# Evacuation of the partial w_in sums in the opening phase: scratch ring, engine split, and the hand-over of that scratch to the first norm statistics

A Trainium2 kernel in raw Bass, reviewed for correctness before it was run.

## The reference

~~~python
import math
import jax
import jax.numpy as jnp
from jax import lax
import numpy as np
import jax, jax.numpy as jnp
D_MODEL = 2048
BATCH = 1
SEQ = 256
DEPTH = 1
MLA_HEADS = 8
QK_NOPE = 128
QK_ROPE = 64
V_HEAD = 128
Q_LORA = 512
KV_LORA = 512
ROPE_THETA = 10000.0
Q_BLOCK = 128
GDN_HEADS = 8
GDN_DK = 128
GDN_DV = 128
CONV_WIDTH = 4
CHUNK = 64
GDN_QK = GDN_HEADS * GDN_DK
GDN_V = GDN_HEADS * GDN_DV
CONV_CH = 2 * GDN_QK + GDN_V
D_FF = ((8 * D_MODEL // 3 + 255) // 256) * 256
EPS = 1e-6
IN_SIZES = (Q_LORA, KV_LORA, QK_ROPE, GDN_QK, GDN_QK, GDN_V, GDN_V, GDN_HEADS, GDN_HEADS, 2 * D_MODEL)
IN_WIDTH = Q_LORA + KV_LORA + QK_ROPE + 2 * GDN_QK + 2 * GDN_V + 2 * GDN_HEADS + 2 * D_MODEL
def _rmsnorm(x, w):
    xf = x.astype(jnp.float32)
    y = xf * lax.rsqrt(jnp.mean(xf * xf, axis=-1, keepdims=True) + EPS)
    return (y * w.astype(jnp.float32)).astype(x.dtype)
def _split_cols(p):
    outs, off = [], 0
    for n in IN_SIZES:
        outs.append(p[..., off:off + n])
        off += n
    return outs
def _rope_tables(positions):
    inv_freq = 1.0 / (ROPE_THETA ** (jnp.arange(0, QK_ROPE, 2, dtype=jnp.float32) / QK_ROPE))
    ang = positions.astype(jnp.float32)[..., None] * inv_freq
    return jnp.cos(ang), jnp.sin(ang)
def _rope(x, cos, sin):
    xf = x.astype(jnp.float32)
    x1, x2 = jnp.split(xf, 2, axis=-1)
    return jnp.concatenate([x1 * cos - x2 * sin, x2 * cos + x1 * sin], axis=-1).astype(x.dtype)
def _mla_branch(c_q, c_kv, k_pe, q_norm, kv_norm, w_uq, w_ukv, cos, sin):
    B, T, _ = c_q.shape
    q = (_rmsnorm(c_q, q_norm) @ w_uq).reshape(B, T, MLA_HEADS, QK_NOPE + QK_ROPE)
    q_nope, q_pe = q[..., :QK_NOPE], q[..., QK_NOPE:]
    q_pe = _rope(q_pe, cos[:, :, None, :], sin[:, :, None, :])
    kv = (_rmsnorm(c_kv, kv_norm) @ w_ukv).reshape(B, T, MLA_HEADS, QK_NOPE + V_HEAD)
    k_nope, v = kv[..., :QK_NOPE], kv[..., QK_NOPE:]
    k_pe = _rope(k_pe, cos, sin)
    scale = (QK_NOPE + QK_ROPE) ** -0.5
    outs = []
    for i in range(T // Q_BLOCK):
        q0, k_end = i * Q_BLOCK, (i + 1) * Q_BLOCK
        s = (jnp.einsum('bqhd,bkhd->bhqk', q_nope[:, q0:k_end], k_nope[:, :k_end])
             + jnp.einsum('bqhr,bkr->bhqk', q_pe[:, q0:k_end], k_pe[:, :k_end]))
        s = s.astype(jnp.float32) * scale
        mask = jnp.arange(k_end)[None, :] <= (q0 + jnp.arange(Q_BLOCK))[:, None]
        p = jax.nn.softmax(jnp.where(mask, s, -jnp.inf), axis=-1).astype(v.dtype)
        outs.append(jnp.einsum('bhqk,bkhd->bqhd', p, v[:, :k_end]))
    return jnp.concatenate(outs, axis=1).reshape(B, T, MLA_HEADS * V_HEAD)
def _causal_conv_silu(u, w):
    kern = w[:, None, :].astype(u.dtype)
    y = lax.conv_general_dilated(u, kern, window_strides=(1,), padding=[(CONV_WIDTH - 1, 0)],
                                 dimension_numbers=('NWC', 'WIO', 'NWC'),
                                 feature_group_count=u.shape[-1])
    return jax.nn.silu(y)
def _l2norm(x):
    xf = x.astype(jnp.float32)
    return xf * lax.rsqrt(jnp.sum(xf * xf, axis=-1, keepdims=True) + EPS)
def _gated_delta_chunked(q, k, v, beta, g):
    B, T, H, DK = q.shape
    DV = v.shape[-1]
    N = T // CHUNK
    to_chunks = lambda a: a.reshape(B, N, CHUNK, H, -1).transpose(0, 3, 1, 2, 4)
    q, k, v = to_chunks(q), to_chunks(k), to_chunks(v)
    beta = beta.reshape(B, N, CHUNK, H).transpose(0, 3, 1, 2)
    g = g.reshape(B, N, CHUNK, H).transpose(0, 3, 1, 2)
    G = jnp.cumsum(g, axis=-1)
    idx = jnp.arange(CHUNK)
    lower = idx[:, None] >= idx[None, :]
    strict = idx[:, None] > idx[None, :]
    diff = G[..., :, None] - G[..., None, :]
    decay = jnp.where(lower, jnp.exp(jnp.where(lower, diff, 0.0)), 0.0)
    kb = k * beta[..., None]
    Lmat = jnp.where(strict, jnp.einsum('bhncd,bhnsd->bhncs', kb, k) * decay, 0.0)
    A = Lmat + jnp.eye(CHUNK, dtype=jnp.float32)
    rhs = jnp.concatenate([v * beta[..., None], kb * jnp.exp(G)[..., None]], axis=-1)
    sol = lax.linalg.triangular_solve(A, rhs, left_side=True, lower=True, unit_diagonal=True)
    u, w = sol[..., :DV], sol[..., DV:]
    attn = jnp.where(lower, jnp.einsum('bhncd,bhnsd->bhncs', q, k) * decay, 0.0)
    def step(S, inp):
        q_c, k_c, u_c, w_c, G_c, a_c = inp
        v_new = u_c - jnp.einsum('bhcd,bhde->bhce', w_c, S)
        o = (jnp.einsum('bhcd,bhde->bhce', q_c * jnp.exp(G_c)[..., None], S)
             + jnp.einsum('bhcs,bhse->bhce', a_c, v_new))
        G_last = G_c[..., -1]
        k_dec = k_c * jnp.exp(G_last[..., None] - G_c)[..., None]
        S = S * jnp.exp(G_last)[..., None, None] + jnp.einsum('bhcd,bhce->bhde', k_dec, v_new)
        return S, o
    xs = tuple(jnp.moveaxis(a, 2, 0) for a in (q, k, u, w, G, attn))
    S0 = jnp.zeros((B, H, DK, DV), jnp.float32)
    _, o = lax.scan(step, S0, xs)
    return o.transpose(1, 0, 3, 2, 4).reshape(B, T, H, DV)
def _gdn_branch(qkv, z, b_logit, a_logit, conv_w, A_log, dt_bias, gdn_norm):
    B, T, _ = qkv.shape
    dtype = qkv.dtype
    qkv = _causal_conv_silu(qkv, conv_w)
    q = _l2norm(qkv[..., :GDN_QK].reshape(B, T, GDN_HEADS, GDN_DK)) * (GDN_DK ** -0.5)
    k = _l2norm(qkv[..., GDN_QK:2 * GDN_QK].reshape(B, T, GDN_HEADS, GDN_DK))
    v = qkv[..., 2 * GDN_QK:].reshape(B, T, GDN_HEADS, GDN_DV).astype(jnp.float32)
    beta = jax.nn.sigmoid(b_logit.astype(jnp.float32))
    g = -jnp.exp(A_log.astype(jnp.float32)) * jax.nn.softplus(a_logit.astype(jnp.float32) + dt_bias.astype(jnp.float32))
    o = _gated_delta_chunked(q, k, v, beta, g)
    o = o * lax.rsqrt(jnp.mean(o * o, axis=-1, keepdims=True) + EPS) * gdn_norm.astype(jnp.float32)
    o = o * jax.nn.silu(z.reshape(B, T, GDN_HEADS, GDN_DV).astype(jnp.float32))
    return o.reshape(B, T, GDN_V).astype(dtype)
def first_inputs(seed: int = 0) -> dict:
    key = jax.random.key(seed)
    ks = jax.random.split(key, 24)
    L, D = DEPTH, D_MODEL
    f32 = jnp.float32
    def nrm(k, shape, fan_in, gain=1.0):
        return gain * fan_in ** -0.5 * jax.random.normal(k, shape, f32)
    def gain(k, shape):
        return 1.0 + 0.02 * jax.random.normal(k, shape, f32)
    x = jax.random.normal(ks[0], (BATCH, SEQ, D), f32)
    c = jax.random.normal(ks[1], (BATCH, D), f32)
    positions = (jnp.arange(SEQ, dtype=jnp.int32)[None, :]
                 + jax.random.randint(ks[2], (BATCH, 1), 0, 1024, dtype=jnp.int32))
    dt = jnp.exp(jax.random.uniform(ks[15], (L, GDN_HEADS), f32, math.log(1e-3), math.log(1e-1)))
    return {
        'x': x,
        'c': c,
        'positions': positions,
        'w_ada': nrm(ks[3], (L, D, 6 * D), D, 0.5),
        'b_ada': 0.01 * jax.random.normal(ks[4], (L, 6 * D), f32),
        'norm_mix': gain(ks[5], (L, D)),
        'norm_ffn': gain(ks[6], (L, D)),
        'w_in': nrm(ks[7], (L, D, IN_WIDTH), D),
        'q_a_norm': gain(ks[8], (L, Q_LORA)),
        'kv_a_norm': gain(ks[9], (L, KV_LORA)),
        'w_uq': nrm(ks[10], (L, Q_LORA, MLA_HEADS * (QK_NOPE + QK_ROPE)), Q_LORA),
        'w_ukv': nrm(ks[11], (L, KV_LORA, MLA_HEADS * (QK_NOPE + V_HEAD)), KV_LORA),
        'w_o_mla': nrm(ks[12], (L, MLA_HEADS * V_HEAD, D), MLA_HEADS * V_HEAD),
        'conv_w': nrm(ks[13], (L, CONV_WIDTH, CONV_CH), CONV_WIDTH),
        'A_log': jnp.log(jax.random.uniform(ks[14], (L, GDN_HEADS), f32, 1.0, 16.0)),
        'dt_bias': dt + jnp.log(-jnp.expm1(-dt)),
        'gdn_norm': gain(ks[16], (L, GDN_DV)),
        'w_o_gdn': nrm(ks[17], (L, GDN_V, D), GDN_V),
        'w_o': nrm(ks[18], (L, D, D), D),
        'w_gate_up': nrm(ks[19], (L, D, 2 * D_FF), D),
        'w_down': nrm(ks[20], (L, D_FF, D), D_FF),
        'final_norm': gain(ks[21], (D,)),
    }
def first_block(x, c, positions, w_ada, b_ada, norm_mix, norm_ffn, w_in, q_a_norm, kv_a_norm,
              w_uq, w_ukv, w_o_mla, conv_w, A_log, dt_bias, gdn_norm, w_o_gdn, w_o,
              w_gate_up, w_down, final_norm):
    cos, sin = _rope_tables(positions)
    c_act = jax.nn.silu(c)
    for l in range(DEPTH):
        mod = c_act @ w_ada[l] + b_ada[l]
        sh_a, sc_a, gt_a, sh_f, sc_f, gt_f = [m[:, None, :] for m in jnp.split(mod, 6, axis=-1)]
        h = _rmsnorm(x, norm_mix[l]) * (1.0 + sc_a) + sh_a
        p = h @ w_in[l]
        c_q, c_kv, k_pe, q_g, k_g, v_g, z, b_logit, a_logit, gate_logits = _split_cols(p)
        y_a = _mla_branch(c_q, c_kv, k_pe, q_a_norm[l], kv_a_norm[l], w_uq[l], w_ukv[l], cos, sin) @ w_o_mla[l]
        qkv = jnp.concatenate([q_g, k_g, v_g], axis=-1)
        y_b = _gdn_branch(qkv, z, b_logit, a_logit, conv_w[l], A_log[l], dt_bias[l], gdn_norm[l]) @ w_o_gdn[l]
        g_a, g_b = jnp.split(jax.nn.sigmoid(gate_logits), 2, axis=-1)
        mix = (g_a * y_a + g_b * y_b) @ w_o[l]
        x = x + gt_a * mix
        h = _rmsnorm(x, norm_ffn[l]) * (1.0 + sc_f) + sh_f
        gate, up = jnp.split(h @ w_gate_up[l], 2, axis=-1)
        x = x + gt_f * ((jax.nn.silu(gate) * up) @ w_down[l])
    return _rmsnorm(x, final_norm)
GRID_W = 64
MIX_WIDTH = D_MODEL
CONV_WIDTH_2 = MIX_WIDTH // 2
NA_HEADS = 16
NA_HEAD_DIM = (MIX_WIDTH - CONV_WIDTH_2) // NA_HEADS
NA_WIDTH = NA_HEADS * NA_HEAD_DIM
CONV_KERNEL = 31
WIN_ROWS_MAX = 8
WIN_COLS = 16
D_FF_2 = 4 * D_MODEL
IN_COLS = 2 * CONV_WIDTH_2 + 3 * NA_WIDTH
RMS_EPS = 1e-6
LN_EPS = 1e-5
NEG_INF = -1e30
def rms_norm(x, g):
    xf = x.astype(jnp.float32)
    y = xf * lax.rsqrt(jnp.mean(xf * xf, axis=-1, keepdims=True) + RMS_EPS)
    return (y * g.astype(jnp.float32)).astype(x.dtype)
def layer_norm(x, g, b):
    xf = x.astype(jnp.float32)
    mu = jnp.mean(xf, axis=-1, keepdims=True)
    xc = xf - mu
    var = jnp.mean(xc * xc, axis=-1, keepdims=True)
    y = xc * lax.rsqrt(var + LN_EPS) * g.astype(jnp.float32) + b.astype(jnp.float32)
    return y.astype(x.dtype)
def conformer_conv_group(a, gate, w_dw, b_dw, ln_g, ln_b):
    u = a * jax.nn.sigmoid(gate)
    u = lax.conv_general_dilated(
        u, w_dw[:, None, :].astype(u.dtype),
        window_strides=(1,),
        padding=[(CONV_KERNEL // 2, CONV_KERNEL // 2)],
        dimension_numbers=("NWC", "WIO", "NWC"),
        feature_group_count=CONV_WIDTH_2,
    ) + b_dw.astype(u.dtype)
    return jax.nn.silu(layer_norm(u, ln_g, ln_b))
def neighbourhood_attention_group(q, k, v, rpb):
    B, T, _ = q.shape
    rows = T // GRID_W
    kr = min(WIN_ROWS_MAX, rows)
    r = np.arange(rows)
    c = np.arange(GRID_W)
    row_start = np.clip(r - kr // 2, 0, rows - kr)
    row_idx = row_start[:, None] + np.arange(kr)[None, :]
    col_start = np.clip(c - WIN_COLS // 2, 0, GRID_W - WIN_COLS)
    col_mask = (c[None, :] >= col_start[:, None]) & (c[None, :] < col_start[:, None] + WIN_COLS)
    dr = row_idx - r[:, None] + (WIN_ROWS_MAX - 1)
    dc = np.clip(c[None, :] - c[:, None], -(WIN_COLS - 1), WIN_COLS - 1) + (WIN_COLS - 1)
    bias = rpb[:, dr[:, None, :, None], dc[None, :, None, :]].astype(jnp.float32)
    def to_grid(t):
        return t.reshape(B, rows, GRID_W, NA_HEADS, NA_HEAD_DIM)
    qg, kg, vg = to_grid(q), to_grid(k), to_grid(v)
    k_rows = kg[:, row_idx]
    v_rows = vg[:, row_idx]
    s = jnp.einsum("brwhd,brkvhd->bhrwkv", qg, k_rows,
                   preferred_element_type=jnp.float32) * (NA_HEAD_DIM ** -0.5)
    s = jnp.where(col_mask[:, None, :], s + bias, NEG_INF)
    p = jax.nn.softmax(s.reshape(B, NA_HEADS, rows, GRID_W, kr * GRID_W), axis=-1)
    p = p.reshape(s.shape).astype(v.dtype)
    o = jnp.einsum("bhrwkv,brkvhd->brwhd", p, v_rows)
    return o.reshape(B, T, NA_WIDTH)
def second_inputs(seed: int = 0) -> dict:
    key = jax.random.key(seed)
    ks = jax.random.split(key, 16)
    f32 = jnp.float32
    x = jax.random.normal(ks[0], (BATCH, SEQ, D_MODEL), f32)
    w_in = jax.random.normal(ks[1], (DEPTH, D_MODEL, IN_COLS), f32) * D_MODEL ** -0.5
    w_dw = jax.random.normal(ks[2], (DEPTH, CONV_KERNEL, CONV_WIDTH_2), f32) * CONV_KERNEL ** -0.5
    b_dw = jax.random.normal(ks[3], (DEPTH, CONV_WIDTH_2), f32) * 0.01
    conv_ln_g = 1.0 + 0.05 * jax.random.normal(ks[4], (DEPTH, CONV_WIDTH_2), f32)
    conv_ln_b = 0.01 * jax.random.normal(ks[5], (DEPTH, CONV_WIDTH_2), f32)
    rpb = 0.02 * jax.random.normal(ks[6], (DEPTH, NA_HEADS, 2 * WIN_ROWS_MAX - 1, 2 * WIN_COLS - 1), f32)
    w_out = jax.random.normal(ks[7], (DEPTH, MIX_WIDTH, D_MODEL), f32) * MIX_WIDTH ** -0.5
    w_up = jax.random.normal(ks[8], (DEPTH, D_MODEL, D_FF_2), f32) * D_MODEL ** -0.5
    w_down = jax.random.normal(ks[9], (DEPTH, D_FF_2, D_MODEL), f32) * D_FF_2 ** -0.5
    pre_mix_g = 1.0 + 0.05 * jax.random.normal(ks[10], (DEPTH, D_MODEL), f32)
    post_mix_g = 1.0 + 0.05 * jax.random.normal(ks[11], (DEPTH, D_MODEL), f32)
    pre_mlp_g = 1.0 + 0.05 * jax.random.normal(ks[12], (DEPTH, D_MODEL), f32)
    post_mlp_g = 1.0 + 0.05 * jax.random.normal(ks[13], (DEPTH, D_MODEL), f32)
    return {"x": x, "w_in": w_in, "w_dw": w_dw, "b_dw": b_dw, "conv_ln_g": conv_ln_g,
            "conv_ln_b": conv_ln_b, "rpb": rpb, "w_out": w_out, "w_up": w_up, "w_down": w_down,
            "pre_mix_g": pre_mix_g, "post_mix_g": post_mix_g, "pre_mlp_g": pre_mlp_g,
            "post_mlp_g": post_mlp_g}
def second_block(x, w_in, w_dw, b_dw, conv_ln_g, conv_ln_b, rpb, w_out, w_up, w_down,
              pre_mix_g, post_mix_g, pre_mlp_g, post_mlp_g):
    splits = [CONV_WIDTH_2, 2 * CONV_WIDTH_2, 2 * CONV_WIDTH_2 + NA_WIDTH, 2 * CONV_WIDTH_2 + 2 * NA_WIDTH]
    for l in range(DEPTH):
        h = rms_norm(x, pre_mix_g[l])
        proj = h @ w_in[l]
        a, gate, q, k, v = jnp.split(proj, splits, axis=-1)
        yc = conformer_conv_group(a, gate, w_dw[l], b_dw[l], conv_ln_g[l], conv_ln_b[l])
        ya = neighbourhood_attention_group(q, k, v, rpb[l])
        mix = jnp.concatenate([yc, ya], axis=-1) @ w_out[l]
        x = x + rms_norm(mix, post_mix_g[l])
        h = rms_norm(x, pre_mlp_g[l])
        f = jnp.square(jax.nn.relu(h @ w_up[l])) @ w_down[l]
        x = x + rms_norm(f, post_mlp_g[l])
    return x
def setup_inputs(seed=0):
    out = dict(first_inputs(seed))
    for name, value in second_inputs(seed + 1).items():
        if name != "x":
            out[name + "_2"] = value
    return out
def reference(
    x, c, positions, w_ada, b_ada, norm_mix, norm_ffn, w_in, q_a_norm, kv_a_norm, w_uq, w_ukv,
    w_o_mla, conv_w, A_log, dt_bias, gdn_norm, w_o_gdn, w_o, w_gate_up, w_down, final_norm,
    w_in_2, w_dw_2, b_dw_2, conv_ln_g_2, conv_ln_b_2, rpb_2, w_out_2, w_up_2, w_down_2,
    pre_mix_g_2, post_mix_g_2, pre_mlp_g_2, post_mlp_g_2,
):
    x = first_block(
        x, c, positions, w_ada, b_ada, norm_mix, norm_ffn, w_in, q_a_norm, kv_a_norm, w_uq,
        w_ukv, w_o_mla, conv_w, A_log, dt_bias, gdn_norm, w_o_gdn, w_o, w_gate_up, w_down,
        final_norm,
    )
    return second_block(
        x, w_in_2, w_dw_2, b_dw_2, conv_ln_g_2, conv_ln_b_2, rpb_2, w_out_2, w_up_2, w_down_2,
        pre_mix_g_2, post_mix_g_2, pre_mlp_g_2, post_mlp_g_2,
    )
_drawn_inputs = setup_inputs
def setup_inputs(seed=0):
    import zlib
    import numpy as np
    out = dict(_drawn_inputs(seed))
    spreads = {}
    factors = {'b_ada': 4.874,
     'norm_mix': 8.0,
     'norm_ffn': 8.0,
     'q_a_norm': 8.0,
     'kv_a_norm': 8.0,
     'gdn_norm': 8.0,
     'b_dw_2': 4.215,
     'conv_ln_b_2': 7.949,
     'rpb_2': 8.0}
    for name, (base, spread) in spreads.items():
        noise = np.random.default_rng([zlib.crc32(name.encode()), seed]).standard_normal(out[name].shape)
        drawn = base * np.exp(spread * noise) if base else spread * noise
        out[name] = jnp.asarray(drawn.astype(out[name].dtype))
    for name, factor in factors.items():
        out[name] = (out[name] * factor).astype(out[name].dtype)
    return out
~~~

## The kernel before

This version passed the check below.

Parts that the change does not touch are left out, as marked.

~~~python
import numpy as np
import concourse.bass as bass
from concourse import mybir
from contextlib import ExitStack
T = 256
NRAW, NEARLY, NHL = 5, 8, 3
LAG, EVLAG, AHEAD = 3, 4, 2
N_TILES = 6864
N_ADA = 192
WOUT_ORDER = [8, 9, 10, 11, 12, 0, 1, 2, 3, 4, 5, 6, 7, 13, 14, 15]
GROUPS = 4
ERA = 17
HAND = 4
TAPS = 4
LAST_ROWS = [(0, 4), (4, 8), (8, 12), (12, 14), (14, 16)]
COLS = {}
_n = 0
for _name, _w in (("c", 16), ("b_ada", 96), ("norm_mix", 16), ("norm_ffn", 16), ("q_a_norm", 4), ("kv_a_norm", 4),
                  ("conv_w", 96), ("gdn_norm", 1), ("final_norm", 16), ("pre_mix", 16), ("post_mix", 16),
                  ("pre_mlp", 16), ("post_mlp", 16), ("w_dw", 248), ("b_dw", 8), ("ln_g", 8), ("ln_b", 8),
                  ("A_log", 8), ("dt_bias", 8), ("eps", 2)):
    COLS[_name] = (_n, _w)
    _n += _w
NCOLS = _n
CONSTS = {}
# ... lines 26 to 30 left out
NCONST = _n
# ... lines 32 to 70 left out
class Walk:
    def __init__(self, mine):
        self.mine = mine
        self.count = {}
        self.tile = 0
        self.pending = []
        self.busy = []
    def do(self, step, sem, *a, n=1, **k):
        at = self.count.get(sem, 0)
        self.count[sem] = at + n
        if step in self.mine:
            self.mine[step](*a, **(dict(k, at=at) if n > 1 else k))
        return (sem, at + n)
    def load(self, step, sem, *a, **k):
        at = self.count.get(sem, 0)
        self.count[sem] = at + 16
        if step in self.mine:
            self.mine[step](*a, **k)
        return (sem, at + 16)
    def now(self):
        return [(s, n) for s, n in self.count.items() if s in SIGNALS]
    def later(self, gen, lag=0, gap=LAG):
        self.pending.append([self.tile + lag, gen, gap])
# ... lines 94 to 115 left out
    def run_pending(self):
        while self.pending:
            self.force()
class Ring:
    def __init__(self, walk, items, free=None):
        self.walk, self.items = walk, items
# ... lines 122 to 128 left out
    def release(self, i, *signals):
        self.free[i] = list(signals)
        assert i not in self.idle
        self.idle.append(i)
def run(gen):
    for _ in gen:
        pass
# ... lines 136 to 153 left out
SIGNALS = ("tile", "hi", "lo", "ada", "mod_p", "mod_v", "pre_a", "pre_v", "ev_a", "ev_v", "ev_g", "ev_p",
           "st_a", "st_v", "st_g", "st_p", "ad_v", "l2_a", "l2_v", "l2_p", "gd_p", "gd_a", "gd_v", "at_p", "at_a",
           "at_v", "at_g", "cv_a", "cv_v", "cv_p", "spin")
LOADS = tuple(f"raw{i}" for i in range(NRAW + NEARLY)) + tuple(f"bias{i}" for i in range(4)) + ("cols", "consts", "x", "pos", "x2", "out")
def program(nc, xT, pos, cols_d, consts_d, wada, wst, bias_d, out, log):
# ... lines 159 to 161 left out
    ALU = mybir.AluOpType
    ACT = mybir.ActivationFunctionType
    AX = mybir.AxisListType.X
    add, sub, mult = ALU.add, ALU.subtract, ALU.mult
    ctx = ExitStack()
    with ctx:
        def sb(name, shape, dt=f32):
            return ctx.enter_context(nc.sbuf_tensor(name, shape, dt))
        RAW = sb("RAW", [128, NRAW, 1024])
        HI = sb("HI", [128, NHL, 1024], f32r)
        LO = sb("LO", [128, NHL, 1024], f32r)
        H1 = sb("H1", [128, 16, 512], f32r)
        h2_at = nc.sbuf_base
        H2 = sb("H2", [128, 16, 512], f32r)
        GBT = nc.alloc_sbuf_tensor_at("GBT", [128, 16, 256], f32, offset=h2_at)
        EARLY = nc.alloc_sbuf_tensor_at("EARLY", [128, NEARLY, 1024], f32, offset=h2_at)
        CO = sb("CO", [128, NCOLS])
        CN = sb("CN", [128, NCONST])
        MOD = sb("MOD", [128, 96])
        SC = sb("SC", [128, 256])
        TV = sb("TV", [128, 4, 256])
        TE = sb("TE", [128, 3, 256])
        RS = sb("RS", [128, 3, 256])
        SQ = sb("SQ", [128, 2, 256])
        ADA = sb("ADA", [128, 1024])
        X = sb("X", [128, 16, 256])
        B1 = sb("B1", [128, 24, 256])
        B2 = sb("B2", [128, 24, 256])
        B3 = sb("B3", [128, 8, 256])
        BANK = [ctx.enter_context(nc.psum_tensor(f"BK{i}", [128, 512], f32)) for i in range(8)]
        S = {n: ctx.enter_context(nc.semaphore("s_" + n)) for n in SIGNALS + LOADS}
# ... lines 193 to 213 left out
        PI = B3[:, 1, :].bitcast(i32)
        KPE, COS, SIN, F, Q = (B3[:, i, :] for i in (0, 2, 3, 4, 5))
        BA, GS = B3[:, 4, :], B3[:, 5, :]
        def gs(o, w=16):
            return GS[:, o:o + w]
        BA_T, BETA, SPX, SPE, GG, GC, GL, BG, DK = (gs(0, 32), gs(32), gs(48), gs(64), gs(80), gs(96), gs(112), gs(128), gs(144))
        EA = GS[:, 160:168]
        KBG, KDEC, VB, AT, LT, CT, MM_, MT = (pair(X, 2 * i) for i in range(8))
        SS, DD, EG, QG, UU = pair(B2, 16), pair(B2, 18), pair(B2, 20), pair(B2, 22), pair(B3, 6)
        SM = SC[:, 64:256]
        FP = SC[:, 48:64]
        RQ, RV = SC[:, 0:2], SC[:, 2:4]
        R12, R1, ACC2 = B3[:, 0, :], B3[:, 1, :], B3[:, 2, :]
        UP = B1[:, 0:9, :].rearrange("p a t -> p (a t)")[:, 0:8 * 286].rearrange("p (j n) -> p j n", j=8)
        CA = [B1[:, 9 + j, :] for j in range(8)]
        BB = [B2[:, 13 + i, :] for i in range(4)]
        MEAN = B2[:, 17, :]
        Y = [B2[:, i, :] for i in range(16)]
        Z = [B1[:, i, :] for i in (8, 9, 10, 11, 16, 17, 18, 19)]
        YA = [B2[:, i, :] for i in range(16)]
        GB = [GBT[:, i, :] for i in range(16)]
        ACC = (ADA[:, :], B2[:, 20:24, :].rearrange("p a t -> p (a t)"))
        PIF = 3.1415925
# ... lines 237 to 271 left out
        def tensor(e):
            q = Engine(e, S)
            def tile(u, i, bk, H, k, wide, second, first, last, lo, h, free):
                q.wait_ge(lo, h, free)
                hh = HI[:, u % NHL, i * 128:i * 128 + 128]
# ... lines 277 to 280 left out
                elif wide:
                    e.matmul(bk[:, :], hh, H[:, k, :], start=first, stop=False, skip_group_check=True)
                    e.matmul(bk[:, 256:512], ll, H[:, k, 0:256], start=False, stop=last, skip_group_check=True).then_inc(S["tile"], 1)
                else:
                    e.matmul(bk[:, 0:256], hh, H[:, k, 0:256], start=first, stop=False, skip_group_check=True)
                    e.matmul(bk[:, 0:256], hh, H[:, k, 256:512], start=False, stop=False, skip_group_check=True)
                    e.matmul(bk[:, 0:256], ll, H[:, k, 0:256], start=False, stop=last, skip_group_check=True).then_inc(S["tile"], 1)
            def mod_sum(bk, acc, summed, free, consts):
# ... lines 289 to 291 left out
                r.then_inc(S["mod_p"], 1)
            def stat_add(bk, t, first, last, square, free):
                q.wait_ge(square, free)
                e.matmul(bk[:, 0:256], cn("ones"), t, start=first, stop=last).then_inc(S["st_p"], 1)
            def stat_sum(bk, tail, squares, free):
                q.wait_ge(squares, free)
                r = e.matmul(bk[:, 0:256], cn("ones"), SQ[:, 0, :], start=True, stop=tail is None)
                if tail:
                    q.wait_ge(tail)
                    r = e.matmul(bk[:, 0:256], cn("ones"), SQ[:, 1, :], start=False, stop=True)
                r.then_inc(S["st_p"], 1)
            def spin(bk, n, free):
# ... lines 304 to 318 left out
            def cumulate(bk, gates, free):
                q.wait_ge(gates, free)
                e.matmul(bk[:, 0:16], cn("tri"), GG, start=True, stop=True)
                e.matmul(bk[:, 16:32], cn("ch"), GG, start=True, stop=True).then_inc(S["l2_p"], 1)
            def row_sum(bk, n, t, first, last, square, free):
                q.wait_ge(square, free)
                e.matmul(bk[0:8, 0:256], cn("slide", 7 - n, 15 - n), t, start=first, stop=last).then_inc(S["l2_p"], 1)
            def spread(bk, n, norm, free):
                q.wait_ge(norm, free)
# ... lines 328 to 507 left out
        def vector(e):
# ... lines 509 to 592 left out
            def rope_sin(dst, t, bk, turned, cos, free, at):
# ... lines 594 to 596 left out
                e.tensor_tensor(dst, dst, t, add).then_inc(S["ev_v"], 1)
            def taps(dst, t, o, first, at):
                q.wait_ge(first)
                for s in (1, 2, 3):
                    q.wait_ge(("ev_v", at + s - 1) if s > 1 else None)
# ... lines 602 to 715 left out
        def gpsimd(e):
            q = Engine(e, S)
            def square_add(p, square, free):
                q.wait_ge(square, free)
                e.tensor_tensor(SQ[:, 0, :], SQ[:, 0, :], B3[:, 6 + p, :], add).then_inc(S["st_g"], 1)
            def scaled_square(j, x, free, before, at):
                q.wait_ge(x, free)
                sq = SQ[:, 1, :]
                e.tensor_scalar(sq, X[:, j, :], col("final_norm", j), None, mult).then_inc(S["st_g"], 1)
                q.wait_ge(("st_g", at + 1), before)
# ... lines 726 to 732 left out
            def part_add(dst, t, copied):
                q.wait_ge(copied)
                e.tensor_tensor(dst, dst, t, add).then_inc(S["ev_g"], 1)
            walk(dict(part_add=part_add, square_add=square_add, scaled_square=scaled_square, bias_mask=bias_mask))
        def walk(mine, log=None):
            w = Walk(mine)
            do, load, later, need, now = w.do, w.load, w.later, w.need, w.now
            st = {"load": 0, "proc": 0, "na": 0, "nl": 0, "la": 0, "ll": 0}
            tv = Ring(w, [TV[:, i, :] for i in range(4)])
            te = Ring(w, [TE[:, i, :] for i in range(3)])
            lbank = Ring(w, BANK[0:3])
            mbank = Ring(w, BANK[3:8])
            kinds = ["A"] * 16
            for g in range(GROUPS - 1):
# ... lines 747 to 787 left out
            def proc_next():
                s = st["proc"]
                slot = slot_of(s)
                if kinds[s] == "A":
# ... lines 792 to 798 left out
                    else:
                        k = do("ada_next", "ada", acc, slot, t, raw(s), ("ada", w.count["ada"]))
                    raw_free[slot] = k
                    if t == 15:
                        def ev():
# ... lines 804 to 807 left out
                            if j < GROUPS:
                                group_tok[j] = do("mod_add2", "mod_v", j, bk, m, tk_cols)
                                mbank.release(bi, group_tok[j])
                                yield
                                yield from adaln(0, 1, "norm_mix", group_tok[j], rs_tok[0], [tk_x] * 16, h_tok, range(4 * j, 4 * j + 4))
                            else:
                                mod_tok[j] = do("mod_add", "mod_v", j, bk, m, tk_cols)
# ... lines 815 to 836 left out
            def blocks(H, toks, k0, wname, kbase, outs, order=None, wide=False):
                ks = list(order or range(len(toks)))
                banks = []
                for g in range(len(outs)):
                    ring = lbank if g < 3 and (lbank.idle or len(mbank.idle) < 3) else mbank
                    bi, bk, fr = ring.get()
                    banks.append(((ring, bi), bk, fr))
                for c, k in enumerate(ks):
                    for g, (n, evac) in enumerate(outs):
                        own, bk, fr = banks[g]
# ... lines 847 to 850 left out
                        if i == 0:
                            feed(u)
                        last = c == len(ks) - 1
                        tok = do("tile", "tile", u, i, bk, H, k0 + k, wide, c % 2 == 1, c == 0, last, lo_tok[u], need(toks, k), fr if c == 0 else None)
                        if last:
# ... lines 856 to 863 left out
                if i != 7:
                    yield
            def block(H, toks, k0, wname, kbase, n, evac, order=None, wide=False):
                return blocks(H, toks, k0, wname, kbase, [(n, evac)], order, wide)
            def copy_out(dst, bk, tok, own, free=None):
# ... lines 869 to 871 left out
            def raw_sum(dst, bk, tok, own, free=None):
                i, t, fr = te.get()
                a = do("copy_sum", "ev_a", t, bk[:, 256:512], tok, fr)
                yield
                v = do("sum_halves", "ev_v", dst, bk, t, a, free)
                te.release(i, v)
                own[0].release(own[1], v)
                return v
# ... lines 880 to 896 left out
            def spin(n):
                bi, bk, fr = mbank.get()
                mbank.release(bi, do("spin", "spin", bk, n, fr))
            class Stats:
                def __init__(self, *waits):
                    self.before = self.body = list(waits)
                    self.first = True
                    self.done = None
                    self.tail = None
                    self.n = 0
                def square(self, src, tok, final=False):
                    if final:
                        self.body = self.before
                        self.tail = self.sq = do("square", "st_a", SQ[:, 1, :], src, tok, self.before)
                        self.before = self.before + [self.tail]
                        return self.tail
                    if self.first:
                        k = self.sq = do("square", "st_a", SQ[:, 0, :], src, tok, self.before)
                        self.first = False
                        self.taken = [self.before, self.before]
                    else:
                        p = self.n % 2
                        self.n += 1
                        k = self.sq = do("square", "st_a", B3[:, 6 + p, :], src, tok, self.taken[p])
                        k = do("square_add", "st_g", p, k, self.before)
                        self.taken[p] = [k]
# ... lines 923 to 948 left out
            gn_tok = do("halve", "pre_v", "gdn_norm", 1, tk_cols)
            rs_tok, h_tok = [None], [None] * 16
            def adaln(shift, scale, normname, m, S_tok, xtoks, out, js, free=None):
                a, b = js[0], js[-1] + 1
                g = do("gain", "ad_v", scale, normname, a, b, m, tk_cols, free)
                def one(j):
                    i, t, fr = tv.get()
                    k = do("normed", "ad_v", t, j, g, S_tok, xtoks[j], fr)
                    yield
                    out[j] = yield from split(H1, j, t, k, free, bias=MOD[:, 16 * shift + j:16 * shift + j + 1])
                    tv.release(i, out[j])
                yield from stagger(one(j) for j in js)
            for _ in range(5):
                proc_next()
            xbi, xbk, xfr = mbank.get()
            for j in range(16):
                i, t, ft = te.get()
                a = do("square", "st_a", t, X[:, j, :], tk_x, ft)
                m = do("stat_add", "st_p", xbk, t, j == 0, j == 15, [a, tk_consts], xfr)
                te.release(i, m)
            for _ in range(6):
                proc_next()
            spin(12)
            fin = rsqrt_steps(RS[:, 0, :], RS[:, 1, :], xbk[:, 0:256], 1.0 / 2048, 1e-6, m)
            next(fin)
            for _ in range(3):
                proc_next()
            rs_tok[0] = whole(fin)
            mbank.release(xbi, rs_tok[0])
            x_stat = m
            for _ in range(2):
                proc_next()
            feed(1)
            while h_tok[3] is None:
                w.force()
            rot_tok = [None]
            def rotary():
                while tk_rest[0] is None:
                    yield
                for _ in range(16):
                    yield
                k = do("angle", "pre_v", tk_pos[0], tk_rest[0], n=4)
                for i in range(4):
                    yield
                    k = do("angle_turn", "pre_v", i, k)
                k = do("angle_clip", "pre_v", k)
                yield
                a1 = do("sine", "pre_a", SIN, F, k)
                yield
                k = do("angle_cos", "pre_v", k, n=2)
                rot_tok[0] = do("sine", "pre_a", COS, Q, k, a1)
            CBLK = [*range(8), 8, 41]
            Q03 = [9 + j for h in range(4) for j in (8 + h, h, 16 + h)]
            Q47 = [9 + j for h in range(4, 8) for j in (8 + h, h, 16 + h)]
            part = {n: B2[:, i, :] for i, n in enumerate(CBLK)} | {n: B1[:, n - 9, :] for n in Q03 + Q47}
            part_tok = {}
            later(rotary(), 8)
            def ev_part(n, first, pool):
                def f(bk, tok, own):
                    if first:
                        part_tok[n] = copy_out(part[n], bk, tok, own)
                    elif pool:
                        i, t, fr = te.get()
                        a = copy_out(t, bk, tok, own, fr)
                        yield
                        part_tok[n] = do("part_add", "ev_g", part[n], t, [a, need(part_tok, n)])
                        te.release(i, part_tok[n])
                    else:
                        part_tok[n] = combine(part[n], bk, part[n], add, tok, own, need(part_tok, n))
                    yield
                return f
            def partial(ks):
                for c, n in enumerate(CBLK + Q03 + Q47):
                    first = ks[0] == 0
                    if first:
                        part_tok[n] = None
                    run(block(H1, h_tok, 0, "w_in", 0, n, ev_part(n, first, c % 2 == 1), ks))
            for k in range(0, 12, 4):
                partial(range(k, k + 4))
            need(h_tok, 15)
            def half_of(n):
                return part[n], need(part_tok, n)
            need(tk_rest, 0)
            tk_cos = need(rot_tok, 0)
            x_used = h_tok[15]
            CQ = [X[:, i, :] for i in range(8)]
            RN = {"kpe": None}
            def rope(dst, src, tok):
                yield
                bi, bk, fr = mbank.get()
                m = do("rope_turn", "ev_p", bk, src, [tok, tk_rest[0]], fr)
                i, t, fr2 = tv.get()
                v2 = do("rope_cos", "ev_v", dst, src, m, None)
                yield
                v = do("rope_sin", "ev_v", dst, t, bk, m, tk_cos, [fr2, v2], n=2)
                mbank.release(bi, v)
                tv.release(i, v)
                return v
            cq_tok = [None] * 8
            SQS = [Stats(x_stat), None]
            def ev_c(j):
                def f(bk, tok, own):
                    half, hk = half_of(j)
                    cq_tok[j] = combine(CQ[j], bk, half, add, tok, own, hk, x_used)
                    yield
                    if j == 4:
                        while SQS[0].done is None:
                            w.force()
                        SQS[1] = Stats(*SQS[0].before, SQS[0].done)
                    SQS[j // 4].square(CQ[j], cq_tok[j])
                    if j % 4 == 3:
                        yield
                        yield from cnorm(j // 4)
                return f
            H2_tok = [None] * 16
            def cnorm(half):
                k = yield from SQS[half].finish_steps(512, 1e-6, *([h_tok[15]] if half == 0 else [need(H2_tok, 3)]))
                name = "q_a_norm" if half == 0 else "kv_a_norm"
                for j in range(4):
                    i, t, fr = tv.get()
                    c = do("scaled", "ev_v", t, CQ[4 * half + j], col(name, j), RS[:, 0, :], mult, mult, k, fr)
                    yield
                    H2_tok[4 * half + j] = yield from split(H2, 4 * half + j, t, c, raw_free[NRAW:])
                    tv.release(i, H2_tok[4 * half + j])
            def ev_kpe(bk, tok, own):
                half, hk = half_of(8)
                k = combine(KPE, bk, half, add, tok, own, hk)
                yield
                RN["kpe"] = yield from rope(KPE, KPE, k)
            qkv_tok = [None] * 24
            lin_tok = {"ba": None}
            raw_tok = [None] * 24
            def ev_qkv(j):
                def f(bk, tok, own):
                    half, hk = half_of(9 + j)
                    raw_tok[j] = combine(B1[:, j, :], bk, half, add, tok, own, hk)
                    yield
                return f
            def qkv_chain():
                def first(j):
                    i, t, fr = tv.get()
                    return i, t, do("tap_first", "ev_a", t, B1[:, j, :], COLS["conv_w"][0] + 4 * j, [raw_tok[j], fr], cw_tok)
                js = [n - 9 for n in Q03 + Q47]
                ahead = None
                for c, j in enumerate(js):
                    while raw_tok[j] is None:
                        yield
                    i, t, a = ahead or first(j)
                    v = do("taps", "ev_v", t, B1[:, j, :], COLS["conv_w"][0] + 4 * j, a, n=3)
                    s1 = do("tanh", "ev_a", B1[:, j, :], t, 1.0, v)
                    ahead = first(js[c + 1]) if c < 23 and raw_tok[js[c + 1]] is not None else None
                    yield
                    qkv_tok[j] = do("scaled", "ev_v", B1[:, j, :], B1[:, j, :], 1.0, t, add, mult, s1)
# ... lines 1102 to 1130 left out
            def l2norm(hg):
# ... lines 1132 to 1135 left out
                for c, (j, n) in enumerate(order):
                    i, t, ft = te.get()
                    a = do("row_square", "l2_a", t, B1[:, j, :], qkv_tok[j], ft)
                    yield
                    m = do("row_sum", "l2_p", bk, n, t, c == 0, c == 7, a, fr)
                    te.release(i, m)
                yield
                need(H2_tok, 7)
# ... lines 1144 to 1160 left out
            LATE = range(12, 16)
            for j in range(8):
                run(block(H1, h_tok, 0, "w_in", 0, j, ev_c(j), LATE))
            run(block(H1, h_tok, 0, "w_in", 0, 8, ev_kpe, LATE))
            run(block(H1, h_tok, 0, "w_in", 0, 41, ev_ba, LATE))
            later(scalars(), 16, 8)
            later(l2norm(0), 0, 6)
            for n in Q03:
                run(block(H1, h_tok, 0, "w_in", 0, n, ev_qkv(n - 9), LATE))
            later(qkv_chain(), 0, TAPS)
            for n in Q47:
                run(block(H1, h_tok, 0, "w_in", 0, n, ev_qkv(n - 9), LATE))
            while None in (cq_tok[7], RN["kpe"], lin_tok["ba"]):
                w.force()
            c_used = [cq_tok[7], RN["kpe"], lin_tok["ba"]]
            pr = Ring(w, [B2[:, 11 + i, :] for i in range(4)], c_used)
            ptr = Ring(w, [B2[:, 9, :], B2[:, 10, :]], c_used)
            qn_r = Ring(w, [B2[:, 0, :], B2[:, 1, :]], c_used)
            kn_r = Ring(w, [B2[:, 2, :], B2[:, 3, :]], c_used)
            qp_r = Ring(w, [B2[:, 4, :], B2[:, 5, :]], c_used)
            vt_r = Ring(w, [B2[:, 6 + i, :].rearrange("p (m n) -> p m n", m=2) for i in range(3)], c_used)
            mst = {}
            av = {}
            mo_tok = [None] * 8
            HD = {}
# ... lines 1186 to 1310 left out
            def ups(h):
                if h % 2 == 0:
                    run(block(H2, H2_tok[0:4], 0, "w_uq", 0, 8 + h // 2, ev_qp(("p", h // 2))))
                run(block(H2, H2_tok[0:4], 0, "w_uq", 0, h, ev_ring(qn_r, ("q", h))))
                run(block(H2, H2_tok[4:8], 4, "w_ukv", 0, h, ev_ring(kn_r, ("k", h))))
                run(block(H2, H2_tok[4:8], 4, "w_ukv", 0, 8 + h, ev_vt(("v", h))))
                later(mla(2 * h), 6)
                later(mla(2 * h + 1), 12)
# ... lines 1319 to 1323 left out
            def gdn():
# ... lines 1325 to 1329 left out
                for hg in range(2):
# ... lines 1331 to 1334 left out
                    for mt in range(2):
# ... lines 1336 to 1367 left out
                        R = {}
# ... lines 1369 to 1456 left out
            def onorm(hg):
                bi, bk, fr = mbank.get()
                for c in range(4):
                    i, t, ft = te.get()
                    a = do("row_square", "l2_a", t, B1[:, 4 * hg + c, :], o_tok[4 * hg + c], ft)
                    yield
                    m = do("row_sum", "l2_p", bk, c, t, c == 0, c == 3, a, fr)
                    te.release(i, m)
                yield
                while rs_busy[0]:
# ... lines 1467 to 1493 left out
            def ev_z(j):
                def f(bk, tok, own):
                    i, t, fr = te.get()
                    a = do("tanh", "ev_a", t, bk[:, 0:256], 0.5, tok, fr)
                    yield
                    z_tok[j] = do("scaled", "ev_v", Z[j], t, 1.0, bk[:, 0:256], add, mult, a, need(hg_done, 0))
                    te.release(i, z_tok[j])
                    own[0].release(own[1], z_tok[j])
                return f
# ... lines 1503 to 1514 left out
            def gate_a(j):
                run(block(H1, h_tok, 0, "w_in", 0, 42 + j, ev_gate(YA, ga_tok, j, mla_free)))
                run(block(H2, mo_tok, 8, "w_o_mla", 0, j, ev_ya(j)))
            def gate_b(j):
                run(block(H1, h_tok, 0, "w_in", 0, 58 + j, ev_gate(GB, gb_tok, j, up_free)))
            later(gdn(), 0, HAND)
            for h in range(8):
# ... lines 1522 to 1531 left out
            for j in range(8):
                run(block(H1, h_tok, 0, "w_in", 0, 33 + j, ev_z(j)))
            for j in range(12, 16):
                gate_a(j)
# ... lines 1536 to 1545 left out
            def ev_yb(j):
                def f(bk, tok, own):
# ... lines 1548 to 1552 left out
                    yield
                    m_tok[j] = yield from split(H1, j, t, v, h1_free, scale=0.5)
                    tv.release(i, m_tok[j])
                return f
            run(blocks(H2, gdn_tok, 8, "w_o_gdn", 0, [(j, ev_yb(j)) for j in range(5)]))
            for j in range(5, 16):
                run(block(H2, gdn_tok, 8, "w_o_gdn", 0, j, ev_yb(j)))
            x_tok = [None] * 16
            ST = Stats(SQS[1].done, *x_free)
# ... lines 1562 to 1580 left out
            ev = ev_res(2, ST, need(x2_tok, 0), False)
            run(blocks(H1, m_tok, 0, "w_o", 0, [(j, ev(j)) for j in range(5)]))
            for j in range(5, 16):
                run(block(H1, m_tok, 0, "w_o", 0, j, ev(j)))
            w.run_pending()
            mid = now()
# ... lines 1587 to 1589 left out
            Sp = ST
            h_tok = [None] * 16
            later(adaln(3, 4, "norm_ffn", [need(mod_tok, i) for i in (6, 7, 8, 9)], rs_tok, x_tok, h_tok, range(16), mid), 0, 1)
            def ffn(cuts, up, first, down_name, ev_down, wide_down):
                at = 0
                for ci, n in enumerate(cuts):
                    f_tok = [None] * n
                    s0 = 0
                    if ci == 0:
                        s0 = first(f_tok)
                    for s in range(s0, n):
                        run(up(at + s, s, f_tok))
                    h1_done[0] = ("tile", w.tile)
                    for j in range(16):
                        run(block(H2, f_tok, 0, down_name, at, j, ev_down(ci, j), wide=wide_down(ci, j)))
                    h2_free[0] = ("tile", w.tile)
                    at += n
                w.run_pending()
            h1_done = [None]
            G_ = {}
            def up1_outs(i, s, f_tok):
                def e1(bk, tok, own):
                    b, t, fr = tv.get()
                    k = yield from raw_sum(t, bk, tok, own, fr)
                    yield
                    c, y, fr = te.get()
                    a = do("sigmoid", "ev_a", y, t, k, fr)
                    yield
                    k = do("tensors", "ev_v", t, t, y, mult, a)
                    te.release(c, k)
                    G_[i] = (b, t, k)
                def e2(bk, tok, own):
# ... lines 1622 to 1632 left out
            def up1(i, s, f_tok):
                for o in up1_outs(i, s, f_tok):
                    yield from blocks(H1, h_tok, 0, "w_gate_up", 0, [o], wide=True)
            def first1(f_tok):
                run(blocks(H1, h_tok, 0, "w_gate_up", 0, up1_outs(0, 0, f_tok) + up1_outs(1, 1, f_tok), wide=True))
                return 2
            h2_free = [mid]
            ST = Stats(Sp.done)
# ... lines 1641 to 1643 left out
            def evd(ci, j):
                f = ev_res(5, ST if ci == 2 else None, None, True)(j)
                def go(bk, tok, own):
# ... lines 1647 to 1651 left out
                    yield
                    u_tok2[j] = yield from split(H1, j, X[:, j, :], x_tok[j], [fp_tok, h1_done[0]], scale=FP[:, j:j + 1])
                return go
            ffn((15, 15, 14), up1, first1, "w_down", evd, lambda ci, j: True)
# ... lines 1656 to 1678 left out
            zero_tok = do("query_zero", "at_v", b2_free)
            qn_r = Ring(w, [B2[:, 18 + 2 * i:20 + 2 * i, :] for i in range(2)], [zero_tok])
            kn_r = Ring(w, [B2[:, 2, :], B2[:, 3, :]], b2_free)
            vt_r = Ring(w, [B2[:, 4 + i, :].rearrange("p (m n) -> p m n", m=2) for i in range(3)], b2_free)
            ptr = Ring(w, [B2[:, 7, :], B2[:, 8, :]], b2_free)
            pr = Ring(w, [B2[:, 9 + i, :] for i in range(4)], b2_free)
            mst.clear()
            HD.clear()
# ... lines 1687 to 1725 left out
            def conv_norm(ready):
# ... lines 1727 to 1733 left out
                for j in range(8):
                    conv_tok[j] = do("conv_center", "cv_v", j, k, m)
                    i, t, ft = te.get()
                    a = do("conv_square", "cv_a", t, j, conv_tok[j], ft)
                    yield
                    m2 = do("conv_square_sum", "cv_p", sq_bk, j, t, a, fr)
                    te.release(i, m2)
                yield
                r = yield from rsqrt_steps(RS[:, 0, :], RS[:, 1, :], sq_bk[:, 0:256], 1.0 / 1024, 1e-5, m2, need(r_tok, "r12"))
# ... lines 1743 to 1745 left out
                def one(j):
                    i, t, fr = tv.get()
                    v = do("conv_norm", "cv_v", t, j, r, fr, n=2)
                    yield
                    b, y, fy = te.get()
                    a = do("conv_tanh", "cv_a", y, t, v, fy)
                    yield
                    v = do("conv_silu", "cv_v", t, y, a)
                    te.release(b, v)
                    yield
                    cat_tok[j] = yield from split(H2, j, t, v, h2_last)
# ... lines 1757 to 1760 left out
            SY = Stats()
            CONV_STEP = 2
# ... lines 1763 to 1769 left out
            for j in range(8):
                for _ in block(H1, u_tok2, 0, "w_in2", 0, j, e_a(j)):
                    next(cg, None)
                for _ in block(H1, u_tok2, 0, "w_in2", 0, 8 + j, e_g(j)):
                    next(cg, None)
                    if j:
# ... lines 1776 to 1841 left out
            def make2(j):
                for b, ev in ((16, e_q(("q", j))), (24, e_r(kn_r, ("k", j))), (32, e_v(("v", j)))):
                    yield from block(H1, u_tok2, 0, "w_in2", 0, b + j, ev)
            for i in range(3):
                next_bias(i)
# ... lines 1847 to 1850 left out
            for j in range(1, 8):
                gen = make2(j)
                for _ in range(6):
                    next(gen, None)
                    next(cg, None)
                    if step < 4 * j:
                        pipe_step(stages, step, 32)
                        step += 1
                run(gen)
            def drain():
                for s in range(step, 36):
# ... lines 1862 to 1867 left out
            ST = SY
            def ev_y(ci, j):
# ... lines 1870 to 1885 left out
                return f
            run(blocks(H2, cat_tok, 0, "w_out2", 0, [(j, ev_y(None, j)) for j in range(5)], WOUT_ORDER))
            for j in range(5, 16):
                run(block(H2, cat_tok, 0, "w_out2", 0, j, ev_y(None, j)))
            w.run_pending()
            y_end = now()
# ... lines 1892 to 1895 left out
            h1_free2 = ("tile", w.tile)
            h_tok = [None] * 16
            r_tok["rx"] = None
            def rows_of(t, a, b):
                return t[:, a:b, :]
            def mlp_rows():
# ... lines 1902 to 1909 left out
                for a, b in [(0, 1), (1, 2)] + [(j, j + 2) for j in range(2, 16, 2)]:
# ... lines 1911 to 1914 left out
                    for j in range(a, b):
                        x_tok[j] = k
                        s = split(H1, j, X[:, j, :], k, h1_free2, scale=col("pre_mlp", j))
                        next(s)
                        if j == a:
                            sq = do("square", "st_a", rows_of(B2, a, b), rows_of(X, a, b), k, None)
                            due += [(i, sq) for i in range(a, b)]
                            yield
                        h_tok[j] = whole(s)
                        yield
                do("root_table", "st_a", n=0)
# ... lines 1926 to 1935 left out
            ST = Stats()
# ... lines 1937 to 1947 left out
            def up2(i, s, f_tok):
                yield from blocks(H1, h_tok, 0, "w_up2", 0, up2_outs(i, s, f_tok), wide=True)
            def first2(f_tok):
                run(blocks(H1, h_tok, 0, "w_up2", 0, [o for i in range(5) for o in up2_outs(i, i, f_tok)], wide=True))
                return 5
            def evd2(ci, j):
# ... lines 1954 to 1980 left out
def kernel(**inp):
# ... lines 1982 to 1984 left out
    I = {k: np.asarray(v) for k, v in inp.items()}
    def feat(v):
        return v.reshape(-1, 128).T
    w_in = I["w_in"][0]
    kpe = w_in[:, 1024:1088]
    ba = w_in[:, 5184:5200]
    pad = np.zeros((2048, 112), np.float32)
    W = {"w_in": np.concatenate([w_in[:, 0:1024], kpe, kpe, w_in[:, 1088:5184], ba, pad, w_in[:, 5200:9296]], axis=1)}
# ... lines 1993 to 2023 left out
    wa = I["w_ada"][0].reshape(16, 128, 12, 1024)
    first = I["w_ada"][0][:, 0:4096].reshape(16, 128, 2, 4, 512).transpose(3, 0, 1, 2, 4).reshape(64, 128, 1024)
    wada = np.concatenate([first, wa[:, :, 4:12].transpose(2, 0, 1, 3).reshape(128, 128, 1024)])
    r = np.arange(4)
    c = np.arange(64)
# ... lines 2029 to 2036 left out
    aps = {n: nc.dram_tensor(n + "_dram", a.shape, mb.dt.from_np(a.dtype), kind="ExternalInput").ap() for n, a in arrays.items()}
    wst = nc.dram_tensor("wst_dram", (N_TILES // 8, 128, 1024), mb.dt.float32, kind="ExternalInput").ap()
    out = nc.dram_tensor("out_dram", (128, 16, 256), mb.dt.float32, kind="ExternalOutput").ap()
# ... lines 2040 to 2050 left out
~~~

## The change

The partial products of `w_in` over the first twelve K rows are added into `part[n]` while the modulation groups are still being computed. The change takes the Vector engine out of these adds: every non-first partial is copied from PSUM by ScalarE into scratch and added by GpSimd. The scratch is a new four-slot ring `pw` over `SQ` and `B3[:, 6:8]`, which are idle in this phase, so the `te` ring stays free for other work. The first `Stats` object, which takes over those buffers, additionally waits for the GpSimd add count.

~~~diff
--- before.py
+++ after.py
@@ -1001,19 +1001,20 @@
             Q03 = [9 + j for h in range(4) for j in (8 + h, h, 16 + h)]
             Q47 = [9 + j for h in range(4, 8) for j in (8 + h, h, 16 + h)]
             part = {n: B2[:, i, :] for i, n in enumerate(CBLK)} | {n: B1[:, n - 9, :] for n in Q03 + Q47}
             part_tok = {}
+            pw = Ring(w, [SQ[:, 0, :], SQ[:, 1, :], B3[:, 6, :], B3[:, 7, :]])
             later(rotary(), 8)
             def ev_part(n, first, pool):
                 def f(bk, tok, own):
                     if first:
                         part_tok[n] = copy_out(part[n], bk, tok, own)
                     elif pool:
-                        i, t, fr = te.get()
+                        i, t, fr = pw.get()
                         a = copy_out(t, bk, tok, own, fr)
                         yield
                         part_tok[n] = do("part_add", "ev_g", part[n], t, [a, need(part_tok, n)])
-                        te.release(i, part_tok[n])
+                        pw.release(i, part_tok[n])
                     else:
                         part_tok[n] = combine(part[n], bk, part[n], add, tok, own, need(part_tok, n))
                     yield
                 return f
@@ -1021,9 +1022,9 @@
                 for c, n in enumerate(CBLK + Q03 + Q47):
                     first = ks[0] == 0
                     if first:
                         part_tok[n] = None
-                    run(block(H1, h_tok, 0, "w_in", 0, n, ev_part(n, first, c % 2 == 1), ks))
+                    run(block(H1, h_tok, 0, "w_in", 0, n, ev_part(n, first, True), ks))
             for k in range(0, 12, 4):
                 partial(range(k, k + 4))
             need(h_tok, 15)
             def half_of(n):
@@ -1044,9 +1045,9 @@
                 mbank.release(bi, v)
                 tv.release(i, v)
                 return v
             cq_tok = [None] * 8
-            SQS = [Stats(x_stat), None]
+            SQS = [Stats(x_stat, ("ev_g", w.count["ev_g"])), None]
             def ev_c(j):
                 def f(bk, tok, own):
                     half, hk = half_of(j)
                     cq_tok[j] = combine(CQ[j], bk, half, add, tok, own, hk, x_used)
~~~

## The check

The check is the build for the chip, then a run in the instruction-level simulator with its race detector on. The run must end, and the outputs must be finite and agree with the reference within bounds. The ways it can end:

A. it passes
B. a data race: two accesses to the same memory (SBUF, PSUM or DRAM) that nothing orders, a PSUM bank conflict among them
C. a semaphore race: a wait that different increments can meet, or an increment or clear that is not ordered with a wait and can change what the wait sees
D. deadlock or hang: instructions wait on each other for ever, whether the build finds the cycle, the simulator stops, or the run times out
E. NaN or inf turns up in an output or on the way
F. wrong values: finite, but they differ from the reference by more than the check allows
G. a read of memory that was never written or still holds another tile's data, or an access out of bounds
H. the build refuses the kernel: no space, an operand or instruction that the hardware rules do not allow, or a check of the builder such as low-precision accumulation
I. the chip stops the program with an error

## The review, before the run

**Hand-over of the `pw` slots to `SQS[0]` (least trusted).** During the partial passes ScalarE writes a slot with `copy_out` and GpSimd reads it in `part_add`. Afterwards ScalarE overwrites the same bytes in `Stats.square`: `SQ[:, 0, :]` for j=0, `B3[:, 6, :]` for j=1, `B3[:, 7, :]` for j=2. The only protection against the GpSimd read is the new wait `("ev_g", w.count["ev_g"])`. That value is frozen when the line is walked, and it counts only the `part_add` calls emitted by then.

Evacuations are deferred generators. `ev_part` yields between `copy_out` and `part_add`, and `later` spaces steps by `LAG` = 3 tiles. `run(block(...))` exhausts the matmul generator, not its evacuation. No `run_pending()` stands between `partial(...)` and `SQS = ...`, only `need(h_tok, 15)`, `need(tk_rest, 0)` and `need(rot_tok, 0)`. These force pending work only while their own token is missing.

Count: 10 + 24 = 34 blocks per pass, and passes k=4 and k=8 use the ring, so there are 68 adds, numbered 0 to 67. A block is 4 tiles. Suppose the last tile is T and the first evacuation step comes about `EVLAG` = 4 tiles after its block. Block 67 then copies near T+4 and adds near T+7. Block 66 copies near T and adds near T+3. The captured value is then about 66 instead of 68.

With slots reused in order, add 66 is in slot 2 (`B3[:, 6, :]`) and add 67 in slot 3 (`B3[:, 7, :]`). Those are the buffers of squares j=1 and j=2. `self.taken = [self.before, self.before]` gives them the stale count.

Could another edge order them?
- `cq_tok[1]` and `cq_tok[2]` come from `combine`, which waits for `hk`. That is the add of block 1 or 2 of the third pass, with `ev_g` near 36 or 37.
- `x_used` is an adaln token, with no link to the last adds.
- The `square_add` token enters `taken[p]` only after these first writes.
- Matmul and bank tokens depend on the ScalarE copy, not on the GpSimd read.

So GpSimd's read and ScalarE's write are unordered. In time the add probably finishes first, so the values may be right, but a race detector would report it.

The escape is that `need(h_tok, 15)` forces enough steps. The last modulation row is processed only about four raw loads (32 tiles) before T, so that token may be slightly late and some forcing is possible. It would have to push the remaining steps of blocks 66 and 67, and nothing requires that. `half_of` does not force them either: `part_tok[n]` still holds the previous pass's token.

**Ring during the passes.** Copy waits for `fr`, add waits for the copy, and release carries the add token. Spacing is 4 tiles and life about 3, so four slots suffice. Safe.

**First use of the slots.** The x statistic uses `te`; the rotary step uses `B3` rows 1 to 5. No earlier user of these four buffers is visible. Safe.

**Accumulation in `part[n]`.** Each add waits for `need(part_tok, n)`, 34 blocks old, by `ev_a` or `ev_g`. Late combines wait for `hk`. Safe.

**PSUM.** GpSimd still touches only SBUF, as the Trainium skill's "PSUM — Partial Sum Buffer" requires. ScalarE's copy carries the bank release. Safe.

**Semaphores.** `ev_g` is raised only by GpSimd, in order; the captured value is reachable. No cycle: ScalarE waits for an add four uses back.

**Later users.** `SQS[1]` and `ST` chain from `SQS[0].done`; `SQ[:, 1, :]` is rewritten by `Stats` only at a final square.

**Numerics and build.** The fp32 copy and add give the same sum; shapes are [128, 256] and no new memory is allocated.

Chances: A 27, B 63, C 2, D 3, E 1, F 2, G 1, H 1, I 0.
Forecast: B.

## The result

The version failed with a data race.

~~~text
RaceCondition: Single-core race (core 0)
WRITE(B3) without proper synchronization with prior op READ(B3) which is Pool instruction #72, but this WRITE is only synchronized with Pool instructions through #71.
Prior Instruction I-14028 :  PL TensorTensor wait:S[s_ev_g]>=33 out=[dt.float32@B1_set+1792:[[6144, 128], [1, 256]]] in=[dt.float32@B1_set+1792:[[6144, 128], [1, 256]], dt.float32@B3_set+1536:[[2048, 128], [1, 256]]] op=AluOpType.add  update:S[s_ev_g]++1
Current Instruction I-2668 : ACT Activation wait:S[s_ev_v]>=18 out=[dt.float32@B3_set+1536:[[2048, 128], [1, 256]]] in=[dt.float32@X_set+256:[[4096, 128], [1, 256]], 0, 1, 0] func=ActivationFunctionType.Square  update:S[s_st_a]++1
~~~

## Why

**Which accesses collide.** `B3_set+1536` is 6 × 256, so both instructions touch `B3[:, 6, :]`. This is slot 2 of the new ring `pw` and also the buffer of the first odd-numbered square in `Stats.square`.

**The read.** The Pool add writes `B1_set+1792` = 7 × 256, which is `part[16]`. In `CBLK + Q03 + Q47`, n=16 (j=7) stands at index 10 + 12 + 10 = 32. Its wait `S[s_ev_g]>=33` is the token that block 32 received in pass k=4, as the 33rd add. The add is therefore that of pass k=8, with index 34 + 32 = 66. It raises `ev_g` to 67, and 66 mod 4 gives slot 2.

**The write.** The `Square` reads `X_set+256` = `CQ[1]`, so it comes from `ev_c(1)`. There `p = self.n % 2` is 0, and the output is `B3[:, 6 + p, :]`.

**Why nothing orders them.** For this square the only cover against the Pool read is `self.taken[0]`, which is `before`. It was filled by `SQS = [Stats(x_stat, ("ev_g", w.count["ev_g"])), None]`. `w.count` counts only what has been walked when that line runs.

The evacuations are deferred: `ev_part` yields between `copy_out` and `part_add`. `run(block(...))` exhausts the block's own generator, not its evacuation. The `need` calls between the passes and that line force pending steps only for other tokens. The add of block 32 had not yet been walked, so the snapshot was at most 66.

The square's other wait, `S[s_ev_v]>=18`, is the token of its source. That leads back to a much earlier add, number 36, through `hk`. ScalarE could therefore pass without the 67th add having read the slot. "through #71" against "#72" fits a snapshot of exactly 66.

**Which changed lines matter.** The faulty line is the snapshot. It became necessary because `pw` was laid over `SQ` and `B3[:, 6:8]`, which `Stats` later takes without going through the ring. Before, the scratch came from `te`, whose slots are handed on with their release tokens. Passing `True` for `pool` doubles the adds and decides which slots the late adds hold. With the old parity block 32 would not have used the ring, but block 33 would, as add 34 in slot 1 (`SQ[:, 1, :]`), which the non-final squares of `Stats` do not write.

**Repair.** No repair is shown. The smallest one the evidence supports is to walk all 2 × 34 adds before the snapshot, not run:

~~~python
while w.count["ev_g"] < 68:
    w.force()
SQS = [Stats(x_stat, ("ev_g", w.count["ev_g"])), None]
~~~

`w.force()` is already used this way for `h_tok[3]`. The wait then covers the last read of every slot, so it adds the missing order and does not merely quiet the checker. It emits some copies and adds earlier, at a cost nothing shown measures.

**Not settled.** The value of the snapshot is inferred, and so is why the 67th add is Pool instruction #72. By the same count slot 3 (`B3[:, 7, :]`, add 68, square of j=2) is exposed too, but the tool printed one report.

## On a chip

The order is missing on a chip as well: the Trainium skill's "Trainium Architecture — The Big Picture" says the engines run in parallel and synchronize only through semaphores, so an early square would add `CQ[1]` squared to `part[16]` in place of the partial sum. By the code the add, besides its place in GpSimd's queue, waits for its copy and an old token, while the square waits for later matmuls and a combine, so the add would probably win. No run shows values damaged.

## The review in hindsight

The review forecast B and was right. What decided it was reading `w.count["ev_g"]` as a number frozen at walk time and setting it against deferred evacuations: "The captured value is then about 66 instead of 68." It then placed add 66 in slot 2, `B3[:, 6, :]`, under the square of j=1, which is the pair of accesses the tool printed.

It also tried the other edges that could have ordered the two: `hk`, `x_used`, the `square_add` token and the bank tokens. It found each too early, too late or unrelated.

The doubt it left open was whether `need(h_tok, 15)` forces the remaining steps. `force` is among the lines left out, so that could not be closed by reading, and the result shows that it did not force enough. No flaw that bears on the forecast appears in the argument.

## What to carry to other kernels

Where a program builder defers work in generators, a semaphore count taken as a wait covers only what has been emitted so far. Count the expected increments (here 34 × 2 = 68) and check that every one has been walked at the line that takes the snapshot. When scratch moves from a ring to buffers that another owner takes without the ring, look for the last reader of each slot and the wait that names it.
